# A change to a kernel

A Trainium2 kernel in raw Bass. Each change is traced through the code before it is run; then its result is given, and at the end why.

## The inputs

From the reference program:

~~~python
D_MODEL = 1024
BATCH = 1
SEQ = 1024
DEPTH = 2
DEC_BATCH = 1
DEC_SEQ = 32
PAST_LEN = 1024
CHUNK = 64
HEAD_DIM = 64
A_HEADS = 8
A_KV = 2
A_GROUP = A_HEADS // A_KV
IDX_HEADS = 4
IDX_DIM = 64
IDX_SCALE = (IDX_DIM ** -0.5) * (IDX_HEADS ** -0.5)
TOPK_MAX = 256
Q_BLOCK = 128
B_HEADS = 4
B_KV = 1
B_GROUP = B_HEADS // B_KV
WINDOW = 128
WIN_CHUNKS = WINDOW // CHUNK
M_HEADS = 4
N_MEM = 256
ROPE_THETA = 10000.0
EPS = 1e-6
A_W = A_HEADS * HEAD_DIM
B_W = B_HEADS * HEAD_DIM
M_W = M_HEADS * HEAD_DIM
MIX_W = A_W + B_W + M_W
IN_WIDTHS = (A_W, A_KV * HEAD_DIM, A_KV * HEAD_DIM, IDX_HEADS * IDX_DIM, IDX_DIM, IDX_HEADS,
             B_W, B_KV * HEAD_DIM, B_KV * HEAD_DIM, M_W, MIX_W)
IN_W = sum(IN_WIDTHS)
kernel_name = "hybrid_stream_dsa_swa_sink_mem_step"
_drawn_inputs = setup_inputs
def setup_inputs(seed: int = 0) -> dict:
    key = jax.random.key(seed)
    ks = jax.random.split(key, 18)
    f32 = jnp.float32
    nrm = lambda k, shape, scale: (jax.random.normal(k, shape, f32) * scale).astype(f32)
    return {
        "x_prompt": nrm(ks[0], (BATCH, SEQ, D_MODEL), 1.0),
        "x_sample": nrm(ks[1], (DEC_BATCH, DEC_SEQ, D_MODEL), 1.0),
        "mem_prompt": nrm(ks[2], (BATCH, N_MEM, D_MODEL), 1.0),
        "cache_a_k": nrm(ks[3], (DEPTH, DEC_BATCH, PAST_LEN, A_KV, HEAD_DIM), 1.0),
        "cache_a_v": nrm(ks[4], (DEPTH, DEC_BATCH, PAST_LEN, A_KV, HEAD_DIM), 1.0),
        "cache_idx_k": nrm(ks[5], (DEPTH, DEC_BATCH, PAST_LEN, IDX_DIM), 1.0),
        "cache_swa_k": nrm(ks[6], (DEPTH, DEC_BATCH, WINDOW, B_KV, HEAD_DIM), 1.0),
        "cache_swa_v": nrm(ks[7], (DEPTH, DEC_BATCH, WINDOW, B_KV, HEAD_DIM), 1.0),
        "cache_mem_k": nrm(ks[8], (DEPTH, DEC_BATCH, N_MEM, M_HEADS, HEAD_DIM), 1.0),
        "cache_mem_v": nrm(ks[9], (DEPTH, DEC_BATCH, N_MEM, M_HEADS, HEAD_DIM), 1.0),
        "g_norm": 1.0 + nrm(ks[10], (DEPTH, D_MODEL), 0.01),
        "w_in": nrm(ks[11], (DEPTH, D_MODEL, IN_W), D_MODEL ** -0.5),
        "sink": nrm(ks[12], (DEPTH, B_HEADS), 0.5),
        "g_mem": 1.0 + nrm(ks[13], (DEPTH, D_MODEL), 0.01),
        "w_mem_kv": nrm(ks[14], (DEPTH, D_MODEL, 2 * M_W), D_MODEL ** -0.5),
        "w_out": nrm(ks[15], (DEPTH, MIX_W, D_MODEL), MIX_W ** -0.5),
        "g_final": 1.0 + nrm(ks[16], (D_MODEL,), 0.01),
    }
def setup_inputs(seed=0):
    import zlib
    import numpy as np
    out = dict(_drawn_inputs(seed))
    spreads = {}
    factors = {'g_norm': 5.248, 'sink': 8.0, 'g_mem': 5.55, 'g_final': 5.716}
    for name, (base, spread) in spreads.items():
        noise = np.random.default_rng([zlib.crc32(name.encode()), seed]).standard_normal(out[name].shape)
        drawn = base * np.exp(spread * noise) if base else spread * noise
        out[name] = __import__('jax').numpy.asarray(drawn.astype(out[name].dtype))
    for name, factor in factors.items():
        out[name] = (out[name] * factor).astype(out[name].dtype)
    return out
~~~

## The kernel

This version passes the check below. Parts that the changes do not touch are left out, as marked.

~~~python
from contextlib import ExitStack
import concourse.bass as bass
from concourse import mybir
ALU = mybir.AluOpType
ACT = mybir.ActivationFunctionType
F32 = mybir.dt.float32
BF16 = mybir.dt.bfloat16
U32 = mybir.dt.uint32
I32 = mybir.dt.int32
AX_X = mybir.AxisListType.X
P = 128
D_MODEL = 1024
KD = D_MODEL // P
SEQ, DEC, PAST, N_MEM, DEPTH = 1024, 32, 1024, 256, 2
CHUNK, HD = 64, 64
NT = SEQ // P
SMP = NT
TILES = NT + 1
NTOK = SEQ + DEC
ROWS = [P] * NT + [DEC]
A_HEADS, A_KV, IDX_HEADS, B_HEADS, M_HEADS = 8, 2, 4, 4, 4
TOPK = min(256, SEQ // 4)
assert TOPK == min(256, (PAST + DEC) // 4)
SM_SCALE = HD ** -0.5
IDX_SCALE = HD ** -0.5 * IDX_HEADS ** -0.5
EPS = 1e-6
NEG = -3.0e38
C_AQ, C_AK, C_AV, C_IQ, C_IK, C_IW, C_BQ, C_BK, C_BV, C_MQ, C_GATE, C_END = (
    0, 512, 640, 768, 1024, 1088, 1092, 1348, 1412, 1476, 1732, 2756)
R_IQ, R_AK, R_IK, R_BQ, R_BK, R_END = 0, 256, 384, 512, 768, 896
NKEYS = [P * (t + 1) for t in range(NT)] + [PAST + DEC]
KEY_OFF = [sum(NKEYS[:t]) for t in range(TILES + 1)]
SEARCHED = [t for t in range(TILES) if NKEYS[t] > TOPK]
NS = len(SEARCHED)
SLOT = [0, 2, 1, 3]
SAMPLE_PARTS = {"KEYS": [(0, 0, 256), (0, 256, 512), (1, 0, 196), (1, 196, 452)],
                "QUERIES": [(0, 0, 256), (0, 256, 512), (1, 0, 256)]}
NORMS = TILES + N_MEM // P
BY_ACT = SEARCHED[-4:-1]
THIRD = NTOK // 3
SEARCH_STEPS = 32
OUT_AT = [[("A", 0, 1), ("A", 1, 0)], [("A", 0, 1)]]
CACHE_GROUPS = 6
def item_list():
    first, then = [("B", 0), ("M", 0), ("A", 0), ("A", 1)], [("B", 0), ("A", 0), ("M", 0), ("A", 1)]
    return [(t, kind, g) for t in range(TILES) for kind, g in (then if t else first)]
def keys_of(item):
    t, kind, _ = item
    return NKEYS[t] if kind == "A" else N_MEM if kind == "M" else P if t == 0 else 2 * P if t < SMP else P + DEC
def groups_of(item):
    n = keys_of(item)
    blocks = [(b, min(P, n - b * P)) for b in range(-(-n // P))]
    at_once = P // ROWS[item[0]]
    if item[1] == "M":
        pairs = [(0, 1), (2, 3)] if at_once == 1 else [range(4)]
        return [[(h, b, w) for h in heads for b, w in blocks] for heads in pairs]
    whole = [blk for blk in blocks if blk[1] == P]
    parts = [whole[k:k + at_once] for k in range(0, len(whole), at_once)] + [[blk] for blk in blocks if blk[1] < P]
    order = range(4) if item[1] == "A" else (0, 2, 1, 3)
    return [[(h, b, w) for b, w in part for h in order] for part in parts]
def reads_scores(item):
    return item[1] == "M" or (item[1] == "B" and item[0] == SMP)
def score_steps(i):
    return [("QK", i, j) for j in range(2 * chunks_of(i) if ITEMS[i][1] == "A" else 1)]
def chunks_of(i):
    return -(-min(NKEYS[ITEMS[i][0]], 1024) // 512)
def ends_scores(i, j):
    return ITEMS[i][1] != "A" or j % chunks_of(i) == chunks_of(i) - 1
def attention_steps():
    steps, late, waiting, held, last_mixes = [], [], [], [], []
    last_group = (len(ITEMS) - 1, len(groups_of(ITEMS[-1])) - 1)
    def finish():
        pv = late.pop(0)
        i, g = pv[1:]
        t, kind, kv = ITEMS[i]
        out = [pv]
        if g == len(groups_of(ITEMS[i])) - 1:
            if kind == "M":
                out.append(("MIX", t, 1))
            elif (kind, kv) == ("A", 1):
                out.append(("MIX", t, 0))
        return out
    def divisors(q):
        t, kind, kv = ITEMS[q[1]]
        done = kind == "M" or ((kind, kv) == ("A", 1) and q == score_steps(q[1])[-1])
        return [("SCALE", t, int(kind == "M")), ("GATE_SCALE", t, int(kind == "M"))] if done else []
    steps += [("EXTRA",)] + score_steps(1)
    waiting += divisors(score_steps(1)[-1])
    for i, it in enumerate(ITEMS):
        nxt = score_steps(i + 2) if i + 2 < len(ITEMS) else []
        groups, given = len(groups_of(it)), 0
        t = it[0]
        for g in range(groups):
            if t and it[1:] + (g,) in OUT_AT[t == SMP]:
                c = OUT_AT[t == SMP].index(it[1:] + (g,))
                steps.append(("OUT", t - 1, c))
                if t + 1 in SEARCHED:
                    steps.append(("MASK", SEARCHED.index(t + 1), c))
                steps.append(("ADD", t - 1, c))
            made = []
            while given < len(nxt) and given * groups <= g * len(nxt):
                steps.append(nxt[given])
                made += divisors(nxt[given])
                given += 1
            if g == groups - 1:
                for q in nxt[given:]:
                    steps.append(q)
                    made += divisors(q)
            held.append(("PT", i, g))
            if len(held) == 2 or (i, g) == last_group:
                steps += held
                mixes, last_mixes = last_mixes, []
                steps += mixes
                while late:
                    for s in finish():
                        (last_mixes if s[0] == "MIX" and s[2] else steps).append(s)
                late += [("PV",) + s[1:] for s in held]
                held.clear()
            if g == 0:
                steps += waiting
                waiting.clear()
            waiting += made
    steps += last_mixes
    while late:
        steps += finish()
    return steps + [s for t, c in ((NT - 1, 1), (SMP, 0)) for s in (("OUT", t, c), ("ADD", t, c))]
def buffer_of(i):
    same = [n for n, it in enumerate(ITEMS) if (it[1] == "A") == (ITEMS[i][1] == "A")]
    at = same.index(i)
    return at % 2, same[at - 2] if at >= 2 else None
def index_steps(t):
    return [("INDEX", t, hp, c) for hp in range(IDX_HEADS // 2) for c in range(-(-NKEYS[t] // 512))]
def plan():
    steps = [("SQUARE", 0), ("SQUARE", 1), ("NORM", 0), ("NORM", 1)]
    for t in range(TILES):
        index = index_steps(t - 2) if t - 2 in SEARCHED else []
# ... lines 137 to 144 left out
    last = index_steps(SMP)
# ... lines 146 to 160 left out
def kv_dmas(b, before):
    return sum(5 if t >= NT - 1 else 3 for t in range(b, before, 2))
# ... lines 163 to 177 left out
ITEMS = item_list()
STEPS = plan()
SCORE_USE, TURN_USE, ATT_GROUP = numbered(STEPS)
INDEX_STEPS = [s for s in STEPS if s[0] == "INDEX"]
QK_DONE = [s[1:] for s in STEPS if s[0] == "QK" and ends_scores(*s[1:])]
def copied_by_dve(a):
    return a % 5 in (1, 3)
def gate_stores(f):
    return 2 if f < 4 else 1
def norm_rows(n):
    return ROWS[n] if n < TILES else P
def turn_use(step, q=0):
    return TURN_USE[step + (("q", q),)]
def hybrid_stream_kernel(nc, x_prompt, x_sample, mem_prompt, cache_a_k, cache_a_v, cache_idx_k,
# ... lines 192 to 195 left out
    with ExitStack() as ctx:
        def sb(name, shape, dt=F32):
            return ctx.enter_context(nc.sbuf_tensor(name, shape, dt))
        first_sem = []
        def sem(name):
            s = ctx.enter_context(nc.semaphore(name))
            first_sem.append(s)
            return s
        score_ps = [ctx.enter_context(nc.psum_tensor(f"score_ps{b}", [P, 1024], F32)) for b in range(2)]
        turn_ps = [ctx.enter_context(nc.psum_tensor(f"turn_ps{b}", [P, 4, P], F32)) for b in range(2)]
        out_a_ps = ctx.enter_context(nc.psum_tensor("out_a_ps", [P, 4, P], F32))
        out_bm_ps = ctx.enter_context(nc.psum_tensor("out_bm_ps", [P, 4, P], F32))
# ... lines 208 to 211 left out
        one = sb("one", [P, 1])
# ... lines 213 to 272 left out
        found, bit, trial, flips, kept = (sb(n, [P, NS], U32) for n in ("found", "bit", "trial", "flips", "kept"))
        count, quota, margin, least, need = (sb(n, [P, NS]) for n in ("count", "quota", "margin", "least", "need"))
# ... lines 275 to 320 left out
            def __init__(self, eng, s):
                self.eng, self.sem, self.n = eng, s, 0
            def link(self, ins):
                self.n += 1
                ins.then_inc(self.sem, 1)
                self.eng.wait_ge(self.sem, self.n)
        def scores_made(eng, step):
            eng.wait_ge(score_full, SCORE_USE[step] + 1)
        def scores_taken(eng, step):
            u = SCORE_USE[step]
            eng.wait_ge(score_free[u % 2], u // 2 + 1)
        def turn_made(eng, step, q=0):
            eng.wait_ge(turn_full, turn_use(step, q) + 1)
        def turn_taken(eng, step, q=0):
            g = turn_use(step, q)
            eng.wait_ge(turn_free[g % 2], g // 2 + 1)
        def probs_written(eng, i, j):
            if reads_scores(ITEMS[i]):
                scores_taken(eng, ("QK", i, j))
            else:
                before = QK_DONE[:QK_DONE.index((i, j)) + 1]
                eng.wait_ge(prob_done, sum(not reads_scores(ITEMS[n]) for n, _ in before))
        def probs_turned(eng, i):
            turn_made(eng, ("PT", i, len(groups_of(ITEMS[i])) - 1))
        def item_buffers(i):
            b, is_a = buffer_of(i)[0], ITEMS[i][1] == "A"
            return (prob_a if is_a else prob_bm)[b], top[b + 2 * is_a], neg_top[b + 2 * is_a]
        def sum_cols(i, j):
            kind, g = ITEMS[i][1:]
            if kind == "A":
                return 4 * (j // 2) + 2 * g + j % 2
            return 8 + 4 * (j // 2) + j % 2 + (0 if kind == "B" else 2)
        def gate_banks(f):
            ps = score_ps[SCORE_USE[("GATE", f)] % 2]
            third = (out_a_ps, out_bm_ps)[SCORE_USE[("GATE", f)] % 2].rearrange("p k n -> p (k n)")
            return ps[:, 0:THIRD], ps[:, 512:512 + THIRD], third[:, 0:THIRD]
        def x_rows(t, layer=DEPTH):
            if layer == 0:
                return x_prompt[0, t * P:(t + 1) * P, :] if t < SMP else x_sample[0]
            return x_dram[t * P:t * P + ROWS[t], :]
        def x_parts(t, layer=DEPTH):
            if t < SMP:
                return [(x_sb[t % 2][:, :], x_rows(t, layer))]
            return [(x_sb[t % 2][DEC * j:DEC * (j + 1), 0:256], x_rows(t, layer)[:, 256 * j:256 * (j + 1)])
                    for j in range(4)]
        def rope_rows(ops, eng, x, w, heads, r, t, seq, before, done):
            half = HD // 2
            def table(c0, c1):
                return rope_sb[0:r, t:t + 1, c0:c1].broadcast_to([r, heads, c1 - c0])
            if t:
                eng.wait_ge(done, t)
            ops.tensor_tensor(w[:, :, 0:half], x[:, :, half:HD], table(HD, HD + half), ALU.mult).then_inc(seq, 1)
            ops.tensor_tensor(w[:, :, half:HD], x[:, :, 0:half], table(HD + half, 2 * HD), ALU.mult
                              ).then_inc(seq, 1)
            eng.wait_ge(seq, before + 2)
            ops.tensor_tensor(x, x, table(0, HD), ALU.mult).then_inc(seq, 1)
            eng.wait_ge(seq, before + 3)
            ops.tensor_tensor(x, x, w, ALU.add).then_inc(done, 1)
        with nc.Block() as block:
            @block.sync
            def _(sp):
                sp.dma_start(rope_sb[:, 0:NT, :], rope_table[0:SEQ, :].rearrange("(t p) c -> p t c", p=P)
                             ).then_inc(rope_loaded, 16)
                sp.dma_start(rope_sb[0:DEC, SMP, :], rope_table[SEQ:NTOK, :]).then_inc(rope_loaded, 16)
                sp.wait_ge(rope_loaded, 32)
# ... lines 386 to 404 left out
        for layer in range(DEPTH):
            with nc.Block() as block:
                @block.sync
                def _(sp):
                    def w_cols(slot, c0, c1):
                        sp.dma_start(w_slot[slot][:, :, 0:c1 - c0],
                                     w_in[layer, :, c0:c1].rearrange("(k p) n -> p k n", p=P)
                                     ).then_inc(w_loaded[slot], 16)
                    def x_load(n):
                        if n >= 2:
                            turn_made(sp, ("NORM", n - 2), 1)
                        src = x_rows(n, layer) if n < TILES else mem_prompt[0, (n - TILES) * P:(n - TILES + 1) * P, :]
                        sp.dma_start(x_sb[n % 2][0:norm_rows(n), :], src).then_inc(x_loaded[n % 2], 16)
# ... lines 418 to 494 left out
                    def w_out_load(c):
                        cols = slice(512 * c, 512 * (c + 1))
                        for g in range(A_KV):
                            at = 4 * HD * g
                            sp.dma_start(w_slot[c][HD * g:HD * (g + 1), 0:4, :],
                                         w_out[layer, at:at + 4 * HD, cols].rearrange("(j d) n -> d j n", d=HD)
                                         ).then_inc(w_out_loaded[c], 16)
                        sp.dma_start(w_slot[c][:, 4:KD, :], w_out[layer, 512:, cols].rearrange("(k p) n -> p k n", p=P)
                                     ).then_inc(w_out_loaded[c], 16)
# ... lines 504 to 515 left out
                    def tile_load(t):
                        if t < 2:
                            for b in range(2):
                                sp.wait_ge(gate_stored[b], 16 * sum(gate_stores(f) for f in range(b, KD, 2)))
                        else:
                            sp.wait_ge(x_stored[t % 2], 16 * (t // 2))
                            sp.wait_ge(mixed_a, t - 1)
                        for tile, rows in x_parts(t, layer):
                            sp.dma_start(tile, rows).then_inc(x_loaded[t % 2], 16)
                        sp.dma_start(gate_sb[t % 2][:, :, 0:ROWS[t]],
                                     gate_dram[:, :, t * P:t * P + ROWS[t]].rearrange("f p n -> p f n")
                                     ).then_inc(gate_loaded[t % 2], 16)
                    def norm_turn(t, bm):
# ... lines 529 to 536 left out
                        for u in range(2):
                            src = rows[4 * u:4 * u + 4, :].rearrange("(a k) q -> a k q", a=1)
                            sp.dma_start(norm_sb[HD * u:HD * (u + 1), 4 * bm:4 * bm + 4, 0:r],
                                         src.broadcast_to([HD, 4, r])).then_inc(norm_loaded[bm], 16)
                    def x_store(t):
                        for c in range(2 if t < SMP else 1):
                            scores_taken(sp, ("OUT", t, c))
                        for tile, rows in x_parts(t):
                            sp.dma_start(rows, tile).then_inc(x_stored[t % 2], 16)
# ... lines 546 to 562 left out
                def _(pe):
                    def score_buffer(step):
                        u = SCORE_USE[step]
                        if u >= 2:
                            pe.wait_ge(score_free[u % 2], u // 2)
                        return score_ps[u % 2]
                    def turn(step, q, blocks, pitch=P):
                        g = turn_use(step, q)
                        if g >= 2:
                            pe.wait_ge(turn_free[g % 2], g // 2)
                        flat = turn_ps[g % 2].rearrange("p k n -> p (k n)")
                        for i, src in enumerate(blocks):
                            r, c = src.shape[0], src.shape[1]
                            last = nc.tensor.transpose(flat[0:c, pitch * i:pitch * i + r], src, ident[0:r, 0:r])
                        last.then_inc(turn_full, 1)
                    def project_sample(out, lhs, parts):
                        for k in range(KD):
                            for j, w in enumerate(parts):
                                part = w(k)
                                last = nc.tensor.matmul(out[DEC * j:DEC * (j + 1), 0:part.shape[1]], lhs(k), part,
                                                        start=(k == 0), stop=(k == KD - 1))
                        return last
                    def project(out, cols, lhs, w, done=None):
                        for k in range(KD):
                            last = nc.tensor.matmul(out[:, 0:cols], lhs(k), w[:, k, 0:cols],
                                                    start=(k == 0), stop=(k == KD - 1))
                        return last
                    for step in STEPS:
# ... lines 591 to 609 left out
                        elif kind == "MEM":
# ... lines 611 to 616 left out
                            for k in range(KD):
                                last = nc.tensor.matmul(out[:, 256:512], lhs(k), mem_wv[k // 4][:, k % 4, :],
                                                        start=(k == 0), stop=(k == KD - 1))
                            last.then_inc(score_full, 1)
                        elif kind == "MEM_T":
                            m = step[1]
# ... lines 623 to 642 left out
                        elif kind == "GATE":
# ... lines 644 to 652 left out
                            for c, o in enumerate(gate_banks(f)):
                                for k in range(KD):
                                    last = nc.tensor.matmul(o, w[:, k, :], hT_v[:, k, THIRD * c:THIRD * (c + 1)],
                                                            start=(k == 0), stop=(k == KD - 1))
                            last.then_inc(score_full, 1)
                        elif kind == "KEYS_T":
                            t = step[1]
# ... lines 660 to 663 left out
                        elif kind == "INDEX":
# ... lines 665 to 672 left out
                            for u in range(2):
                                half = slice(HD * u, HD * (u + 1))
                                last = nc.tensor.matmul(out[0:r, 512 * u:512 * u + w],
                                                        iqT[half, hp, t * P:t * P + r],
                                                        ikT[half, k0:k0 + w], start=True, stop=True)
                            last.then_inc(score_full, 1)
                        elif kind == "QUERIES_T":
                            t = step[1]
# ... lines 681 to 684 left out
                        elif kind == "EXTRA":
                            out = score_buffer(step)
                            for h in range(A_HEADS):
                                g, j = h // 4, h % 4
                                last = nc.tensor.matmul(out[0:DEC, 512 * g + DEC * j:512 * g + DEC * (j + 1)],
                                                        aqT[HD * g:HD * (g + 1), j, SEQ:NTOK],
                                                        akT[HD * g:HD * (g + 1), SEQ + PAST:SEQ + PAST + DEC],
                                                        start=True, stop=True)
                            last.then_inc(score_full, 1)
                        elif kind == "QK":
                            i, j = step[1:]
# ... lines 696 to 708 left out
                            else:
                                for hh in range(4):
# ... lines 711 to 719 left out
                                    last = nc.tensor.matmul(out[0:r, 256 * SLOT[hh]:256 * SLOT[hh] + k.shape[1]], q, k,
                                                            start=True, stop=True)
                            last.then_inc(score_full, 1)
                        elif kind == "PT":
                            i, g = step[1:]
# ... lines 725 to 731 left out
                        elif kind == "PV":
# ... lines 733 to 751 left out
                            else:
                                out = out_a_ps[:, 2 * g:2 * g + 2, 0:r] if what == "A" else out_bm_ps[:, 0:2, 0:r]
                                for m, (_, b, w) in enumerate(group[::4]):
                                    for u in range(2):
# ... lines 756 to 760 left out
                                        last = nc.tensor.matmul(out[HD * u:HD * (u + 1)], v,
                                                                p.rearrange("p (h n) -> p h n", h=2),
                                                                start=first and m == 0,
                                                                stop=final and m == len(group) // 4 - 1)
                            last.then_inc(pv_done, 1)
                        elif kind == "OUT":
                            t = step[1]
# ... lines 768 to 781 left out
                def _(act):
                    def scores(step):
                        u = SCORE_USE[step]
                        act.wait_ge(score_full, u + 1)
                        return score_ps[u % 2], score_free[u % 2]
                    def turned(step, q=0):
                        g = turn_use(step, q)
                        act.wait_ge(turn_full, g + 1)
                        return turn_ps[g % 2], turn_free[g % 2]
                    counted = 0
                    for step in STEPS:
                        kind = step[0]
                        if kind == "COUNT":
                            counted += 1
                            act.wait_ge(trial_ready, counted)
                            for c, t in enumerate(BY_ACT):
                                r, i = ROWS[t], SEARCHED.index(t)
                                ins = nc.scalar.activation(signs[c][0:r, 0:NKEYS[t]], bias[0:r, KEY_OFF[t]:KEY_OFF[t + 1]],
                                                           ACT.Sign, bias=neg_trial[0:r, i:i + 1],
                                                           accum_out=count[0:r, i:i + 1])
                            ins.then_inc(act_counted, 1)
                        elif kind == "SQUARE":
# ... lines 804 to 808 left out
                            nc.scalar.activation(square_out[0:r, :], x_sb[n % 2][0:r, :], ACT.Square,
                                                 accum_out=sumsq[0:r, n:n + 1]).then_inc(square_done, 1)
                        elif kind == "CACHE":
                            c = step[1]
# ... lines 813 to 842 left out
                            def put(dst, c0, c1):
                                if t == SMP:
                                    slot, at = (0, c0 - C_AK) if c1 <= C_IK else (1, c0 - C_IK)
                                    j, off = next((j, at - p0) for j, (s, p0, p1) in enumerate(SAMPLE_PARTS[kind])
                                                  if s == slot and p0 <= at < p1)
                                    return nc.scalar.copy(dst, ps[DEC * j:DEC * (j + 1), off:off + c1 - c0])
                                c0, c1 = (c0 - C_AK, c1 - C_AK) if c1 <= C_IK else (c0 + second, c1 + second)
                                return nc.scalar.copy(dst, ps[0:r, c0:c1])
# ... lines 851 to 911 left out
                        elif kind == "QK":
# ... lines 913 to 916 left out
                            if not ends_scores(i, j):
                                continue
                            act.wait_ge(neg_top_done, QK_DONE.index((i, j)) + 1)
                            if what == "A":
                                pair = j // chunks_of(i)
# ... lines 922 to 951 left out
                def _(pool):
                    for step in STEPS:
                        kind = step[0]
                        if kind == "SQUARE":
# ... lines 956 to 958 left out
                            nc.gpsimd.tensor_scalar(meansq[0:r, n:n + 1], sumsq[0:r, n:n + 1], 1.0 / D_MODEL, EPS,
                                                    ALU.mult, ALU.add).then_inc(mean_done, 1)
                            pool.wait_ge(mean_done, n + 1)
                            nc.gpsimd.tensor_tensor(rstd[0:r, n:n + 1], meansq[0:r, n:n + 1], half_neg[0:r, 0:1],
# ... lines 963 to 970 left out
                        elif kind == "GATE_SCALE":
# ... lines 972 to 975 left out
                            nc.gpsimd.tensor_tensor(gate_sb[t % 2][:, k, 0:r], gate_sb[t % 2][:, k, 0:r],
                                                    norm_sb[:, k, 0:r], ALU.mult).then_inc(gate_scaled[bm], 1)
                @block.vector
                def _(dve):
                    order = Order(dve, dve_seq)
                    link = order.link
                    def signal(ins, s, value):
                        ins.then_inc(s, 1)
                        dve.wait_ge(s, value)
                    def scores(step):
                        u = SCORE_USE[step]
                        dve.wait_ge(score_full, u + 1)
                        return score_ps[u % 2], score_free[u % 2]
                    def turned(step, q=0):
                        g = turn_use(step, q)
                        dve.wait_ge(turn_full, g + 1)
                        return turn_ps[g % 2], turn_free[g % 2]
                    def scored(i):
                        t = SEARCHED[i]
                        return bias[0:ROWS[t], KEY_OFF[t]:KEY_OFF[t + 1]]
                    def top_k():
                        link(nc.vector.memset(least[:, :], 0.0))
                        link(nc.vector.memset(found[:, :], 1 << 31))
                        link(nc.vector.memset(bit[:, :], 1 << 31))
                        per_step = 1 + NS - len(BY_ACT) + 4
                        search_step(0, 0, order.n, per_step)
                        order.n += per_step
                        link(nc.vector.tensor_scalar(flips[:, :].bitcast(I32), found[:, :].bitcast(I32), 31, 2 ** 31 - 1,
                                                     ALU.arith_shift_right, ALU.bitwise_and))
                        link(nc.vector.tensor_tensor(found[:, :], found[:, :], flips[:, :], ALU.bitwise_xor))
                        base = order.n
                        with dve.Fori(0, SEARCH_STEPS - 1) as i:
                            search_step(i, 1, base, per_step)
                        order.n = base + (SEARCH_STEPS - 1) * per_step
                    act_cols = slice(SEARCHED.index(BY_ACT[0]), SEARCHED.index(BY_ACT[-1]) + 1)
                    def need_of_tile(i):
                        r, n = ROWS[SEARCHED[i]], NKEYS[SEARCHED[i]]
                        x, v = scored(i), found[0:r, i:i + 1].bitcast(F32)
                        equal, rank = tie_a[0:r, 0:n], tie_b[0:r, 0:n]
                        if SEARCHED[i] in BY_ACT:
                            low, part = least[0:r, i:i + 1], margin[0:r, i:i + 1]
                            link(nc.vector.tensor_scalar(rank, x, v, None, ALU.is_gt, ALU.add,
                                                         accum_out=count[0:r, i:i + 1]))
                            link(nc.vector.tensor_scalar(equal, x, v, 3.4e38, ALU.is_le, ALU.mult))
                            link(nc.vector.tensor_tensor_reduce(rank, equal, x, 1.0, 3.4e38, ALU.add, ALU.min, low))
                            link(nc.vector.tensor_scalar(part, count[0:r, i:i + 1], float(TOPK), None, ALU.is_ge))
                            link(nc.vector.tensor_tensor(low, low, part, ALU.mult))
                            link(nc.vector.tensor_scalar(part, part, -1.0, 1.0, ALU.mult, ALU.add))
                            link(nc.vector.tensor_tensor(v, v, part, ALU.mult))
                            link(nc.vector.tensor_tensor(v, v, low, ALU.add))
                        link(nc.vector.tensor_scalar(rank, x, v, None, ALU.is_gt, ALU.add,
                                                     accum_out=count[0:r, i:i + 1]))
                        link(nc.vector.tensor_scalar(need[0:r, i:i + 1], count[0:r, i:i + 1], -1.0, float(TOPK),
                                                     ALU.mult, ALU.add))
                    def mask_tile(i):
                        r, n = ROWS[SEARCHED[i]], NKEYS[SEARCHED[i]]
                        x, v = scored(i), found[0:r, i:i + 1].bitcast(F32)
                        equal, rank = tie_a[0:r, 0:n], tie_b[0:r, 0:n]
                        link(nc.vector.tensor_scalar(equal, x, v, None, ALU.is_equal))
                        link(nc.vector.tensor_tensor_scan(rank, one[0:r, 0:1].broadcast_to([r, n]), equal, 0.0,
                                                          ALU.mult, ALU.add))
                        link(nc.vector.scalar_tensor_tensor(out=equal, in0=rank, scalar=need[0:r, i:i + 1], in1=equal,
                                                            op0=ALU.is_le, op1=ALU.mult))
                        link(nc.vector.scalar_tensor_tensor(out=equal, in0=x, scalar=v, in1=equal,
                                                            op0=ALU.is_gt, op1=ALU.add))
                        link(nc.vector.tensor_scalar(x, equal, 1.0, -NEG, ALU.subtract, ALU.mult))
                    def search_step(i, before, base, per_step):
                        seq = [0]
                        def linked(ins):
                            seq[0] += 1
                            ins.then_inc(dve_seq, 1)
                            dve.wait_ge(dve_seq, i * per_step + (base + seq[0]))
                        linked(nc.vector.tensor_tensor(trial[:, :], found[:, :], bit[:, :], ALU.bitwise_xor))
                        value = trial[:, :].bitcast(F32)
                        nc.vector.tensor_scalar(neg_trial[:, act_cols], value[:, act_cols], -1.0, None, ALU.mult
                                                ).then_inc(trial_ready, 1)
                        for c, t in enumerate(SEARCHED):
                            if t not in BY_ACT:
                                linked(nc.vector.tensor_scalar(tie_a[0:ROWS[t], 0:NKEYS[t]], scored(c),
                                                               value[0:ROWS[t], c:c + 1], None, ALU.is_ge, ALU.add,
                                                               accum_out=count[0:ROWS[t], c:c + 1]))
                        dve.wait_ge(act_counted, i + (before + 1))
                        linked(nc.vector.tensor_tensor(margin[:, :], count[:, :], quota[:, :], ALU.subtract))
                        linked(nc.vector.scalar_tensor_tensor(out=kept[:, :], in0=margin[:, :], scalar=-0.25,
                                                              in1=bit[:, :], op0=ALU.is_ge, op1=ALU.mult))
                        linked(nc.vector.tensor_tensor(found[:, :], found[:, :], kept[:, :], ALU.bitwise_xor))
                        linked(nc.vector.tensor_scalar(bit[:, :], bit[:, :], 1, None, ALU.logical_shift_right))
                        assert seq[0] == per_step
                    tie_a, tie_b = relu_sb
                    for step in STEPS:
                        kind = step[0]
                        if kind == "SQUARE":
# ... lines 1068 to 1070 left out
                            nc.vector.tensor_scalar(x_sb[n % 2][0:r, :], x_sb[n % 2][0:r, :], rstd[0:r, n:n + 1], None,
                                                    ALU.mult).then_inc(x_normed, 1)
                        elif kind == "NORM":
                            n = step[1]
# ... lines 1075 to 1124 left out
                            for b in range(2):
                                dve.wait_ge(kv_stored[b], 16 * kv_dmas(b, TILES))
                            for t in range(TILES):
                                if t not in SEARCHED:
                                    s = bias[:, KEY_OFF[t]:KEY_OFF[t + 1]]
                                    link(nc.vector.memset(s, 0.0))
                                    link(nc.vector.memset(s[0:CHUNK, NKEYS[t] - CHUNK:], NEG))
                            top_k()
                        elif kind == "MASK":
                            (need_of_tile, mask_tile)[step[2]](step[1])
                        elif kind == "QK":
                            i, j = step[1:]
                            t, what, g = ITEMS[i]
                            r = ROWS[t]
                            prob, top_b, neg_b = item_buffers(i)
                            ps, free = scores(step)
                            if j == 0 and buffer_of(i)[1] is not None:
                                probs_turned(dve, buffer_of(i)[1])
                            if what == "A":
# ... lines 1144 to 1166 left out
                                nc.vector.tensor_scalar(neg_b[0:r, top_at:top_at + 2],
                                                        top_b[0:r, 4 * c + top_at:4 * c + top_at + 2], -SM_SCALE, None,
                                                        ALU.mult).then_inc(neg_top_done, 1)
                                continue
                            w = keys_of(ITEMS[i])
# ... lines 1172 to 1230 left out
                        elif kind == "ADD":
# ... lines 1232 to 1236 left out
                            if t == SMP:
                                nc.vector.tensor_tensor(x_sb[t % 2][:, 0:256], ps[:, 0:256], x_sb[t % 2][:, 0:256],
                                                        ALU.add).then_inc(free, 1)
                                continue
                            nc.vector.tensor_tensor(x_sb[t % 2][0:r, cols], ps[0:r, 0:512], x_sb[t % 2][0:r, cols],
                                                    ALU.add).then_inc(free, 1)
            lo = min(s.num for s in layer_sems)
            hi = max(s.num for s in layer_sems)
# ... lines 1245 to 1249 left out
        with nc.Block() as block:
            @block.sync
            def _(sp):
                sp.dma_start(g_final_sb, g_final.rearrange("(a n) -> a n", a=1).broadcast_to([P, D_MODEL])
                             ).then_inc(params_loaded, 16)
                for t in range(TILES):
                    sp.dma_start(last_x[t][0:ROWS[t], :], x_rows(t)).then_inc(last_loaded[t], 16)
                for t in range(TILES):
                    sp.wait_ge(x_added, t + 1)
                    dst = y_prompt[0, t * P:(t + 1) * P, :] if t < SMP else y_sample[0]
                    sp.dma_start(dst, last_x[t][0:ROWS[t], :]).then_inc(x_stored[t % 2], 16)
                for b in range(2):
                    sp.wait_ge(x_stored[b], 16 * len(range(b, TILES, 2)))
            @block.scalar
            def _(act):
                for t in range(TILES):
                    r = ROWS[t]
                    act.wait_ge(last_loaded[t], 16)
                    if t:
                        act.wait_ge(square_done, t)
                    nc.scalar.activation(square_out[0:r, :], last_x[t][0:r, :], ACT.Square,
                                         accum_out=sumsq[0:r, t:t + 1]).then_inc(square_done, 1)
            @block.gpsimd
            def _(pool):
                for t in range(TILES):
                    r = ROWS[t]
                    pool.wait_ge(square_done, t + 1)
                    nc.gpsimd.tensor_scalar(meansq[0:r, t:t + 1], sumsq[0:r, t:t + 1], 1.0 / D_MODEL, EPS,
                                            ALU.mult, ALU.add).then_inc(mean_done, 1)
                    pool.wait_ge(mean_done, t + 1)
                    nc.gpsimd.tensor_tensor(rstd[0:r, t:t + 1], meansq[0:r, t:t + 1], half_neg[0:r, 0:1],
                                            ALU.pow).then_inc(rstd_done, 1)
            @block.vector
            def _(dve):
                dve.wait_ge(params_loaded, 16)
                for t in range(TILES):
                    r = ROWS[t]
                    dve.wait_ge(rstd_done, t + 1)
                    nc.vector.scalar_tensor_tensor(out=last_x[t][0:r, :], in0=last_x[t][0:r, :],
                                                   scalar=rstd[0:r, t:t + 1], in1=g_final_sb[0:r, :],
                                                   op0=ALU.mult, op1=ALU.mult).then_inc(x_added, 1)
_INS = ["x_prompt", "x_sample", "mem_prompt", "cache_a_k", "cache_a_v", "cache_idx_k", "cache_swa_k", "cache_swa_v",
        "cache_mem_k", "cache_mem_v", "g_norm", "w_in", "sink", "g_mem", "w_mem_kv", "w_out", "g_final"]
_OUTS = [(1, SEQ, D_MODEL), (1, DEC, D_MODEL), (DEPTH, 1, SEQ, 2, 64), (DEPTH, 1, SEQ, 2, 64), (DEPTH, 1, SEQ, 64),
# ... lines 1294 to 1296 left out
def rope_constants():
    import numpy as np
    half = HD // 2
    freq = np.float32(10000.0) ** (-np.arange(half, dtype=np.float32) / np.float32(half))
    pos = np.concatenate([np.arange(SEQ), PAST + np.arange(DEC)]).astype(np.float32)
    ang = pos[:, None] * freq[None, :]
    c, s = np.cos(ang), np.sin(ang)
    return np.concatenate([c, c, -s, s], axis=1).astype(np.float32)
def kernel(**inputs):
# ... lines 1306 to 1311 left out
    for name in _INS:
        a = _np.ascontiguousarray(inputs[name])
        arrays[f"in_{name}_dram"] = a
        args.append(nc.dram_tensor(f"in_{name}_dram", a.shape, _mybir.dt.from_np(a.dtype), kind="ExternalInput").ap())
    table = rope_constants()
    arrays["rope_table_dram"] = table
    args.append(nc.dram_tensor("rope_table_dram", table.shape, F32, kind="ExternalInput").ap())
    args.append(nc.dram_tensor("x_scratch", (NTOK, D_MODEL), F32, kind="Internal").ap())
    args.append(nc.dram_tensor("gate_scratch", (KD, P, NTOK), F32, kind="Internal").ap())
    args.append(nc.dram_tensor("norm_scratch", (2, 2, 8, P), F32, kind="Internal").ap())
    for i, shape in enumerate(_OUTS):
        args.append(nc.dram_tensor(f"out_{i}_dram", shape, F32, kind="ExternalOutput").ap())
# ... lines 1324 to 1327 left out
~~~

## The check

Each version is built for the chip and then run in the instruction-level simulator with its race detector on. The run must end, and the outputs must be finite and agree with the reference within bounds. A version can fail by a data race, a semaphore race, a deadlock, NaN or inf, wrong values, a read of memory that it has not written, or a refusal by the build. The simulator fills memory that was never written with NaN and refuses most reads of bytes that still belong to an earlier tile.

## Change 1, to the kernel above

~~~diff
--- before.py
+++ after.py
@@ -39,7 +39,7 @@
 BY_ACT = SEARCHED[-4:-1]
 THIRD = NTOK // 3
 SEARCH_STEPS = 32
-OUT_AT = [[("A", 0, 1), ("A", 1, 0)], [("A", 0, 1)]]
+OUT_AT = [[("A", 0, 1), ("M", 0, 0)], [("A", 0, 1)]]
 CACHE_GROUPS = 6
 def item_list():
     first, then = [("B", 0), ("M", 0), ("A", 0), ("A", 1)], [("B", 0), ("A", 0), ("M", 0), ("A", 1)]
@@ -66,8 +66,10 @@
     return -(-min(NKEYS[ITEMS[i][0]], 1024) // 512)
 def ends_scores(i, j):
     return ITEMS[i][1] != "A" or j % chunks_of(i) == chunks_of(i) - 1
+def mask_parts(t):
+    return list(range(0 if t in BY_ACT else 3, 9))
 def attention_steps():
-    steps, late, waiting, held, last_mixes = [], [], [], [], []
+    steps, late, waiting, held, last_mixes, masks = [], [], [], [], [], []
     last_group = (len(ITEMS) - 1, len(groups_of(ITEMS[-1])) - 1)
     def finish():
         pv = late.pop(0)
@@ -90,12 +92,14 @@
         nxt = score_steps(i + 2) if i + 2 < len(ITEMS) else []
         groups, given = len(groups_of(it)), 0
         t = it[0]
+        if it[1] == "B" and t and t + 1 in SEARCHED:
+            masks = [("MASK", SEARCHED.index(t + 1), k) for k in mask_parts(t + 1)]
         for g in range(groups):
             if t and it[1:] + (g,) in OUT_AT[t == SMP]:
                 c = OUT_AT[t == SMP].index(it[1:] + (g,))
                 steps.append(("OUT", t - 1, c))
-                if t + 1 in SEARCHED:
-                    steps.append(("MASK", SEARCHED.index(t + 1), c))
+                while masks and (c or masks[0][2] < 6):
+                    steps.append(masks.pop(0))
                 steps.append(("ADD", t - 1, c))
             made = []
             while given < len(nxt) and given * groups <= g * len(nxt):
@@ -116,6 +120,8 @@
                         (last_mixes if s[0] == "MIX" and s[2] else steps).append(s)
                 late += [("PV",) + s[1:] for s in held]
                 held.clear()
+                if masks and masks[0][2] < 3:
+                    steps.append(masks.pop(0))
             if g == 0:
                 steps += waiting
                 waiting.clear()
@@ -124,6 +130,18 @@
     while late:
         steps += finish()
     return steps + [s for t, c in ((NT - 1, 1), (SMP, 0)) for s in (("OUT", t, c), ("ADD", t, c))]
+def scalar_order(steps):
+    order, scores, last = [], [], None
+    for s in steps:
+        if last == "PT" != s[0]:
+            order += scores
+            scores = []
+        if s[0] == "QK" and s[1] and not reads_scores(ITEMS[s[1]]):
+            scores.append(s)
+        else:
+            order.append(s)
+        last = s[0]
+    return order + scores
 def buffer_of(i):
     same = [n for n, it in enumerate(ITEMS) if (it[1] == "A") == (ITEMS[i][1] == "A")]
     at = same.index(i)
@@ -789,7 +807,7 @@
                         act.wait_ge(turn_full, g + 1)
                         return turn_ps[g % 2], turn_free[g % 2]
                     counted = 0
-                    for step in STEPS:
+                    for step in scalar_order(STEPS):
                         kind = step[0]
                         if kind == "COUNT":
                             counted += 1
@@ -1008,37 +1026,41 @@
                             search_step(i, 1, base, per_step)
                         order.n = base + (SEARCH_STEPS - 1) * per_step
                     act_cols = slice(SEARCHED.index(BY_ACT[0]), SEARCHED.index(BY_ACT[-1]) + 1)
-                    def need_of_tile(i):
+                    def mask_part(i, k):
                         r, n = ROWS[SEARCHED[i]], NKEYS[SEARCHED[i]]
                         x, v = scored(i), found[0:r, i:i + 1].bitcast(F32)
                         equal, rank = tie_a[0:r, 0:n], tie_b[0:r, 0:n]
-                        if SEARCHED[i] in BY_ACT:
-                            low, part = least[0:r, i:i + 1], margin[0:r, i:i + 1]
+                        low, part = least[0:r, i:i + 1], margin[0:r, i:i + 1]
+                        if k == 0:
                             link(nc.vector.tensor_scalar(rank, x, v, None, ALU.is_gt, ALU.add,
                                                          accum_out=count[0:r, i:i + 1]))
+                        elif k == 1:
                             link(nc.vector.tensor_scalar(equal, x, v, 3.4e38, ALU.is_le, ALU.mult))
+                        elif k == 2:
                             link(nc.vector.tensor_tensor_reduce(rank, equal, x, 1.0, 3.4e38, ALU.add, ALU.min, low))
                             link(nc.vector.tensor_scalar(part, count[0:r, i:i + 1], float(TOPK), None, ALU.is_ge))
                             link(nc.vector.tensor_tensor(low, low, part, ALU.mult))
                             link(nc.vector.tensor_scalar(part, part, -1.0, 1.0, ALU.mult, ALU.add))
                             link(nc.vector.tensor_tensor(v, v, part, ALU.mult))
                             link(nc.vector.tensor_tensor(v, v, low, ALU.add))
-                        link(nc.vector.tensor_scalar(rank, x, v, None, ALU.is_gt, ALU.add,
-                                                     accum_out=count[0:r, i:i + 1]))
-                        link(nc.vector.tensor_scalar(need[0:r, i:i + 1], count[0:r, i:i + 1], -1.0, float(TOPK),
-                                                     ALU.mult, ALU.add))
-                    def mask_tile(i):
-                        r, n = ROWS[SEARCHED[i]], NKEYS[SEARCHED[i]]
-                        x, v = scored(i), found[0:r, i:i + 1].bitcast(F32)
-                        equal, rank = tie_a[0:r, 0:n], tie_b[0:r, 0:n]
-                        link(nc.vector.tensor_scalar(equal, x, v, None, ALU.is_equal))
-                        link(nc.vector.tensor_tensor_scan(rank, one[0:r, 0:1].broadcast_to([r, n]), equal, 0.0,
-                                                          ALU.mult, ALU.add))
-                        link(nc.vector.scalar_tensor_tensor(out=equal, in0=rank, scalar=need[0:r, i:i + 1], in1=equal,
-                                                            op0=ALU.is_le, op1=ALU.mult))
-                        link(nc.vector.scalar_tensor_tensor(out=equal, in0=x, scalar=v, in1=equal,
-                                                            op0=ALU.is_gt, op1=ALU.add))
-                        link(nc.vector.tensor_scalar(x, equal, 1.0, -NEG, ALU.subtract, ALU.mult))
+                        elif k == 3:
+                            link(nc.vector.tensor_scalar(rank, x, v, None, ALU.is_gt, ALU.add,
+                                                         accum_out=count[0:r, i:i + 1]))
+                            link(nc.vector.tensor_scalar(need[0:r, i:i + 1], count[0:r, i:i + 1], -1.0, float(TOPK),
+                                                         ALU.mult, ALU.add))
+                        elif k == 4:
+                            link(nc.vector.tensor_scalar(equal, x, v, None, ALU.is_equal))
+                        elif k == 5:
+                            link(nc.vector.tensor_tensor_scan(rank, one[0:r, 0:1].broadcast_to([r, n]), equal, 0.0,
+                                                              ALU.mult, ALU.add))
+                        elif k == 6:
+                            link(nc.vector.scalar_tensor_tensor(out=equal, in0=rank, scalar=need[0:r, i:i + 1], in1=equal,
+                                                                op0=ALU.is_le, op1=ALU.mult))
+                        elif k == 7:
+                            link(nc.vector.scalar_tensor_tensor(out=equal, in0=x, scalar=v, in1=equal,
+                                                                op0=ALU.is_gt, op1=ALU.add))
+                        else:
+                            link(nc.vector.tensor_scalar(x, equal, 1.0, -NEG, ALU.subtract, ALU.mult))
                     def search_step(i, before, base, per_step):
                         seq = [0]
                         def linked(ins):
@@ -1131,7 +1153,7 @@
                                     link(nc.vector.memset(s[0:CHUNK, NKEYS[t] - CHUNK:], NEG))
                             top_k()
                         elif kind == "MASK":
-                            (need_of_tile, mask_tile)[step[2]](step[1])
+                            mask_part(*step[1:])
                         elif kind == "QK":
                             i, j = step[1:]
                             t, what, g = ITEMS[i]
~~~

### Trace

1. The hunks in order.
 - `OUT_AT`: the second entry moves from `("A", 1, 0)` to `("M", 0, 0)`. This shifts `SCORE_USE` numbers and the `score_ps` halves.
 - `mask_parts(t)`: new, parts 0..8 or 3..8.
 - `attention_steps`: a `masks` list is filled at item B, popped at OUT, and popped once after each PT run for parts below 3.
 - `scalar_order`: new, defers QK steps whose exponent does not read PSUM.
 - Scalar loop: iterates `scalar_order(STEPS)`. Touches `neg_top_done`, `prob_done`, `score_free` and the row sums.
 - Vector: `need_of_tile` and `mask_tile` become `mask_part(i, k)`. Touches `tie_a`, `tie_b`, `count`, `least`, `margin`, `found`, `need`, `bias` and `dve_seq`.
 - Dispatch: `mask_part(*step[1:])`.

2. OUT placement. For t >= 1 the items are B, A0, M, A1, with indices 4t..4t+3. `groups_of` gives M two groups at 128 rows, so `("M",0)+(0,)` matches once per tile. A0 at t=1 has two blocks, so `("A",0,1)` exists and c=0 comes first. At t=7, OUT(6,1) lands in M(7). At t=8 only c=0 is placed, and OUT(7,1) still comes from the final `return`. Every OUT appears exactly once.

3. Does OUT(t-1,1) now run before its operands exist? OUT(t-1,0) at A0 group 1 already follows both MIX steps of t-1, and it contracts over all of the mixed rows. The c=1 step still follows c=0. The wait lines in 768 to 781 are left out, but the printed order keeps the producers earlier. Moving the reader earlier leaves any overwrite by tile t's MIX later than it. `x_store` waits for `("OUT", t, c)` by its step number, so its threshold follows.

4. Do the score buffers stay consistent? `SCORE_USE` comes from the new STEPS. PE waits `score_free[u % 2] >= u // 2` before use u, and every reader looks up the same `SCORE_USE[step]`. ADD increments `free` once. OUT(t-1,1) and ADD(t-1,1) stand together except for the masks, which wait on nothing from PE. PE therefore waits only for DVE to pass them. `gate_banks` relies on parity only within a GATE use, by lookup.

5. Are all mask parts issued, and in time? `BY_ACT = SEARCHED[-4:-1]` is [5, 6, 7].
 - t=1: masks are for tile 2, parts 3..8. At OUT c=0, `masks[0][2] < 6` pops 3, 4, 5. At c=1, 6, 7, 8 are popped.
 - t=4: masks are for tile 5, parts 0..8. PT runs in B and A0 pop up to three, one each. Any of 0..2 left are popped at c=0 along with 3..5, in order.
 - t=7: tile 8 starts at 3 and is finished in M(7).
 The masked `bias` is first read by DVE at QK of A0(t+1), item 4t+5. It is emitted during item 4t+3, which is A1(t). M(t) comes before that, so part 8 precedes the read. The list is empty when B(t+1) refills it.

6. Do the parts compute the old values? Parts 0, 1 and 2 are the old `BY_ACT` branch in order, part 3 the old count and need, and 4..8 the old `mask_tile`. Operands and engine are unchanged. Each instruction is still in `link`, which increments `dve_seq` and waits for `self.n`, so a later part reads finished data. That settles the same-engine read-after-write, which the Trainium skill's VectorE page says the DRAIN does not protect.

7. New exposure: `equal` and `rank` must survive between parts. For t=1, part 5 writes `tie_b` and part 6 reads it in M(1), with ADD and QK steps between. `equal` from part 4 must survive likewise. `tie_a, tie_b = relu_sb` are the two buffers. `top_k()` itself uses `tie_a`. Of the printed DVE attention code, QK uses `prob`, `top_b` and `neg_b`, and ADD uses `x_sb`. Lines 1144 to 1166 and 1172 to 1230 are left out. No printed line writes `relu_sb` in the gap. `count[:, i]`, `margin[:, i]` and `least[:, i]` are also written only by masks after `top_k`.

8. `scalar_order`, by hand. `last == "PT" != s[0]` means the previous step was PT and this one is not, so deferred steps flush straight after a PT run. Item 0 is never deferred because `s[1]` is 0. Item 1 is M, which reads scores, so it is not deferred either. The trailing `return order + scores` loses nothing.

9. Could PE need an exponent that ACT has placed behind that PE work? QK(i+2) is emitted within item i, before the item's last `held.append`. If `held` is empty after item i, a PT run closed item i. If one is held, item i+1 group 0 completes the pair (i,last),(i+1,0). Either way the run contains no group of item i+2, and the flush follows it. Example: A0(5) is item 21, emitted during item 19. Its exponent is placed after the run ending with item 19 or with item 20 group 0, ahead of PT(21,0). The ACT copies in that run need only exponents of items up to i+1, which flushed at an earlier run by the same argument. No cycle closes here.

10. Could SCALE wait for a deferred exponent? Divisors made in item i go to `waiting`, which is emitted at group 0 of item i+1 after that group's PT run, if any. Step 9 puts a run between, and SCALE itself or an earlier non-PT step triggers the flush. Tile 0's SCALE(0,1) needs B item 0 and M item 1, both undeferred. For later tiles B(t) is emitted in M(t-1) and flushed by the time M(t) is emitted in B(t), so the B sum still precedes the M sum.

11. Do the semaphore counts survive an M exponent passing an A exponent? `prob_done` counts only non-score-reading items, and those keep their relative order. M completion uses `score_free`, whose use u cannot exist before u-2 was freed. `neg_top_done` is incremented by DVE in QK_DONE order. ACT waits `index + 1`, and after M's higher wait the lower one simply passes. The M exponent needs DVE's M step, which waits for `probs_turned` of M(t-1), long flushed. A pending A0(t) exponent is not needed for it.

12. Is a deferred exponent's operand overwritten meanwhile? DVE rewrites `prob` and `neg_top` of a buffer only after `probs_turned` of the previous same-buffer item. PE turned that item only after `probs_written`, hence after its exponent. The delayed read stays protected. For non-reading items the exponent reads `prob`, not `score_ps`, and DVE holds the `free` handle, so PE is not held up by the delay. Lines 913 to 916 and 922 to 951 are left out, but the `reads_scores` split in `probs_written` shows this division.

13. Names and order: `mask_parts` uses `BY_ACT`, defined above it. `scalar_order` uses `ITEMS` only when called, after its definition. COUNT steps keep their order, so `trial_ready` matches `counted`.

14. Weighing. The riskiest new access is the read of `tie_a` and `tie_b` in part 6, after other DVE work. It is closed by `link` and by the absence of any printed writer of `relu_sb` in the attention phase. The ACT reordering is closed by the PT run that always lies between QK(i+2) and both its SCALE and its PT. No fault follows from the printed lines, so the forecast is a pass, with residual doubt in the omitted vector and scalar lines.

Verdict before the run: it passes the check (chance of passing: 87 in 100).

### Result

The version passed the check. It also gave the right result on a Trainium2 chip.

## Why change 1 passed

A near version deadlocked:

~~~text
DeadlockException: Deadlock detected!
simulate(): machine quiescent with 28 timeline(s) still parked — deadlock:
  core 0 I-1500: parked on SemWait { wait: SyncWait { sync_type: semaphore, id: 129, ant_name: Some("score_free0"), wait_mode: sem_ge_imm, wait_value: Some(29), wait_reg: None }, receive_overhead_ns: 29 }
  core 0 I-232: parked on SemWait { wait: SyncWait { sync_type: semaphore, id: 149, ant_name: Some("inv_made_bm"), wait_mode: sem_ge_imm, wait_value: Some(1), wait_reg: None }, receive_overhead_ns: 0 }
[cut]
~~~

From that version to this one:

~~~diff
--- before.py
+++ after.py
@@ -137,5 +137,5 @@
             order += scores
             scores = []
-        if s[0] == "QK" and s[1]:
+        if s[0] == "QK" and s[1] and not reads_scores(ITEMS[s[1]]):
             scores.append(s)
         else:
~~~

The easiest place to break is the choice of exponents that `scalar_order` delays. The rule comes from the code: Scalar may postpone work past a PT run only if PE can reach that run without it. An item in `reads_scores` has its exponent read `score_ps` and free it; the others read `prob`. The line that keeps this right is `if s[0] == "QK" and s[1] and not reads_scores(ITEMS[s[1]])`.

The near version lacks the last term, so it delays M of tile 0, item 1. PE's order is QK(1), then QK(2,0) and QK(2,1), all before the first run PT(0,0), PT(1,0). With `numbered` (left out) counting uses in step order, QK(2,1) is two uses after QK(1), so it takes the same buffer and waits in `score_buffer` for it. Scalar frees that buffer only after the PT run, and PE cannot reach the run.

The wait `score_free0` >= 29 is likely this PE wait. `inv_made_bm` >= 1 fits too: `("SCALE", 0, 1)` is issued in item 0 before any PT run, and its M sums likely come from the delayed exponent. The message names neither engine nor step. For delayed items, a PT run always lies before their own PT and SCALE.

The trace in hindsight. Steps 9 and 10 decide it, with step 12 on who holds the score buffer.

Step 5 is false: "PT runs in B and A0 pop up to three". Tile 4 starts with 35 earlier groups, so one is held. Before the OUT at A0 group 1 only two runs close, so parts 0 and 1 are popped there and part 2 at the OUT.

Step 10 is false for t=1: "B(t) is emitted in M(t-1)". B(1) is item 4, emitted in item 2, which is A0 of tile 0. The flush argument still holds.

Steps 3, 7 and 12 rested partly on left-out lines: OUT's operands, other writers of `relu_sb`, and the exponent's source. The right results in the simulator and on the chip support them.

To carry over. When one engine's steps are delayed past another step, check for each delayed step whether it frees a buffer that the producer needs before reaching that point, starting with the first items, where no earlier PT run exists.
